# A change to a kernel

A Trainium2 kernel in raw Bass. Each change is traced through the code before it is run; then its result is given, and at the end why.

## The inputs

From the reference program:

~~~python
D_MODEL = 1024
BATCH = 1
SEQ = 512
DEPTH = 1
CHUNK = 64
D_MIX = D_MODEL
D_POOL = D_MIX // 2
D_LRU = D_MIX - D_POOL
POOL_WINDOWS = (2, 4, 8, 16)
POOL_GROUPS = len(POOL_WINDOWS)
POOL_GW = D_POOL // POOL_GROUPS
LRU_HEADS = 8
LRU_HD = D_LRU // LRU_HEADS
CONV_W = 4
LRU_C = 8.0
PEER_HEADS = 8
PEER_NKEYS = 128
PEER_N = PEER_NKEYS * PEER_NKEYS
PEER_DKEY = 256
PEER_TOPK = 16
PEER_BLOCK = 128
LN_EPS = 1e-5
ALPHA = (2.0 * DEPTH) ** 0.25
BETA = (8.0 * DEPTH) ** -0.25
kernel_name = "hybrid_pool_rglru_peer_deepnorm_adaln"
_drawn_inputs = setup_inputs
def setup_inputs(seed: int = 0) -> dict:
    key = jax.random.key(seed)
    ks = jax.random.split(key, 32)
    f32 = jnp.float32
    D = D_MODEL
    L = DEPTH
    def nrm(k, shape, s):
        return jax.random.normal(k, shape, f32) * s
    gate_slots = jnp.repeat(jnp.array([0.0, 0.0, 1.0, 0.0, 0.0, 1.0], f32), D)
    a_c = jax.random.uniform(ks[15], (L, D_LRU), f32, 0.9, 0.999)
    a0 = a_c ** (1.0 / LRU_C)
    return {
        "x": nrm(ks[0], (BATCH, SEQ, D), 1.0),
        "c": nrm(ks[1], (BATCH, D), 1.0),
        "ln0_g": 1.0 + nrm(ks[2], (D,), 0.02),
        "ln0_b": nrm(ks[3], (D,), 0.02),
        "ada_w": nrm(ks[4], (L, D, 6 * D), 0.2 * D ** -0.5),
        "ada_b": gate_slots + nrm(ks[5], (L, 6 * D), 0.02),
        "w_in": nrm(ks[6], (L, D, D_POOL + 2 * D_LRU), D ** -0.5),
        "pool_w": nrm(ks[7], (L, POOL_GROUPS, POOL_GW, POOL_GW), POOL_GW ** -0.5),
        "pool_scale": 1.0 + nrm(ks[8], (L, D_POOL), 0.02),
        "conv_w": nrm(ks[9], (L, CONV_W, 1, D_LRU), CONV_W ** -0.5),
        "conv_b": nrm(ks[10], (L, D_LRU), 0.02),
        "lru_wa": nrm(ks[11], (L, LRU_HEADS, LRU_HD, LRU_HD), LRU_HD ** -0.5),
        "lru_ba": nrm(ks[12], (L, LRU_HEADS, LRU_HD), 0.02),
        "lru_wx": nrm(ks[13], (L, LRU_HEADS, LRU_HD, LRU_HD), LRU_HD ** -0.5),
        "lru_bx": nrm(ks[14], (L, LRU_HEADS, LRU_HD), 0.02),
        "lru_lambda": jnp.log(a0) - jnp.log1p(-a0),
        "w_out": nrm(ks[16], (L, D_MIX, D), BETA * D_MIX ** -0.5),
        "ln1_g": 1.0 + nrm(ks[17], (L, D), 0.02),
        "ln1_b": nrm(ks[18], (L, D), 0.02),
        "peer_wq": nrm(ks[19], (L, D, PEER_HEADS * PEER_DKEY), D ** -0.5),
        "peer_k1": nrm(ks[20], (L, PEER_NKEYS, PEER_DKEY // 2), (PEER_DKEY // 2) ** -0.5),
        "peer_k2": nrm(ks[21], (L, PEER_NKEYS, PEER_DKEY // 2), (PEER_DKEY // 2) ** -0.5),
        "peer_u": nrm(ks[22], (L, PEER_N, D), D ** -0.5),
        "peer_v": nrm(ks[23], (L, PEER_N, D), BETA),
        "ln2_g": 1.0 + nrm(ks[24], (L, D), 0.02),
        "ln2_b": nrm(ks[25], (L, D), 0.02),
    }
def setup_inputs(seed=0):
    import zlib
    import numpy as np
    out = dict(_drawn_inputs(seed))
    spreads = {}
    factors = {'lru_ba': 19.445, 'lru_bx': 5.725, 'ln2_g': 8.167, 'ln2_b': 8.021, 'pool_scale': 2.791}
    for name, (base, spread) in spreads.items():
        noise = np.random.default_rng([zlib.crc32(name.encode()), seed]).standard_normal(out[name].shape)
        drawn = base * np.exp(spread * noise) if base else spread * noise
        out[name] = __import__('jax').numpy.asarray(drawn.astype(out[name].dtype))
    for name, factor in factors.items():
        out[name] = (out[name] * factor).astype(out[name].dtype)
    return out
~~~

## The kernel

This version passes the check below. Parts that the changes do not touch are left out, as marked.

~~~python
from contextlib import ExitStack
import concourse.bass as bass
from concourse import mybir
from concourse.alu_op_type import AluOpType as ALU
F32 = mybir.dt.float32
F32R = mybir.dt.float32r
F16 = mybir.dt.float16
U32 = mybir.dt.uint32
I32 = mybir.dt.int32
ACT = mybir.ActivationFunctionType
AX = mybir.AxisListType
P = 128
D = 1024
KD = D // P
S = 512
TB = S // P
DENSE = TB - 1
SD = DENSE * P
# ... lines 19 to 23 left out
H = 8
DK = 256
NK = 128
K = 16
PICKS = H * K
CHUNK_C = 512
# ... lines 30 to 33 left out
    (("wq", 0), 0), (("wq", 1), 3), (("wq", 2), 1), (("wq", 3), 2))
BY_VECTOR = (6, 6, 6, 5)
NSPLIT = len(BY_VECTOR)
MOD_UPPER = 64
# ... lines 38 to 44 stand in the diff
LN_EPS = 1e-5
ALPHA = 2.0 ** 0.25
LRU_C = 8.0
DROPPED = -3.0e38
PAD_P = max(WINDOWS)
PAD_C = 4
NT = NK
GT = 2
RT = 2 * GT
OUTS = 2 * DENSE
NGROUP = NT // GT
PER = 4
# ... lines 57 to 65 stand in the diff
STEPS = DENSE * 2 * 4
BATCH = PAIRS * TOK
# ... lines 68 to 74 stand in the diff
_n = 0
for _name, _w in (("c", 8), ("ada_b", 48), ("ln0_g", 8), ("ln0_b", 8), ("ln1_g", 8), ("ln1_b", 8),
                  ("pool_scale", 4), ("conv_b", 4), ("lru_ba", 4), ("lru_bx", 4), ("lam", 4),
                  ("conv_w", 16)):
# ... lines 79 to 81 left out
ROWS = ("ln0_g", "ln0_b", "ln1_g", "ln1_b", "ln2_g", "ln2_b", "gate1_b", "gate2_b")
FIN_PARTS = ((slice(0, D),),) * (DENSE - 1) + ((slice(0, D // 2), slice(D // 2, D)),) + ((slice(0, D),),)
BANKS_X = (2, 3, 4, 5, 6)
BANKS_R = (4, 5, 6, 2, 4, 5, 6, 4)
# ... lines 86 to 97 stand in the diff
AT_EXP = T_TURN - 2
AT_TURN = KD - 2
C_ID, C_IOTA, C_ONE, C_MEAN, C_EPS, C_CNT = 0, P, 2 * P, 3 * P, 3 * P + 1, 3 * P + 2
NCONST = C_CNT + NG * PAD_P
class Chain:
    def __init__(self, eng, sem, reg=None, per=0):
        self.eng, self.sem, self.reg, self.per, self.n = eng, sem, reg, per, 0
    def link(self, ins):
        ins.then_inc(self.sem, 1)
        self.n += 1
        self.eng.wait_ge(self.sem, self.n if self.reg is None else self.reg * self.per + self.n)
def build(nc, x, cols, rows, consts, ada_w, w_in, w_out, wq, pool_w, wa, wx, k1t, k2t, ut, u, v, out):
    ctx = ExitStack()
    with ctx:
        def sb(name, shape, dt=F32):
            return ctx.enter_context(nc.sbuf_tensor(name, shape, dt))
        def sem(name):
            return ctx.enter_context(nc.semaphore(name))
        gates = nc.dram_tensor("gates_dram", [NT // 2, P, NST, 2 * STAGE_T], F32, kind="Internal").ap()
        x_dram = nc.dram_tensor("x_between_dram", [TB, P, D], F32, kind="Internal").ap()
        early = nc.dram_tensor("early_dram", [T_EARLY, P, SD], F32, kind="Internal").ap()
        bank = [ctx.enter_context(nc.psum_tensor(f"bank{i}", [P, 512], F32)) for i in range(8)]
        row_g = sb("row_g", [P, D])
        row_b = sb("row_b", [P, D])
        row_gate = sb("row_gate", [P, D])
# ... lines 123 to 134 left out
        before = ExitStack()
        ARENA = 23552
        wbuf = before.enter_context(nc.sbuf_tensor("wbuf", [P, SLOTS * KD * CHUNK_C], F32))
        arena = before.enter_context(nc.sbuf_tensor("arena", [P, ARENA], F32))
# ... lines 139 to 143 left out
        v_raw = sb("v_raw", [P, RT, D])
        first_rows = sb("first_rows", [P, 2, D])
        gate_in = sb("gate_in", [P, 2, NST, 2, STAGE_T])
# ... lines 147 to 158 left out
        w_raw = sb("w_raw", [P, 2 * GT, SD])
# ... lines 160 to 163 left out
        ones = cst[:, C_ONE:C_ONE + P]
# ... lines 165 to 176 left out
        def carve(spec):
            at, got = 0, []
# ... lines 179 to 201 left out
        part = arena[:, ARENA - 2 * CHUNK_C:].rearrange("p (b n) -> p b n", b=2)
# ... lines 203 to 227 left out
        def last_v(j):
            return tuple(t[:, 4 * j:4 * j + 4, :].rearrange("p (m k) n -> p m (k n)", m=2) for t in (h_hi, h_lo))
        def last_w(j):
            return tuple(t.rearrange("p g k e -> p (g k e)")[:, 2 * j * SD:2 * (j + 1) * SD]
                         .rearrange("p (m n) -> p m n", m=2) for t in (u_hi, u_lo))
        s_x = [sem(f"x_landed{n}") for n in range(TB)]
        s_piece = [sem(f"piece_landed{n}") for n in range(SLOTS)]
        s_u = [sem(f"u_landed{n}") for n in range(RT)]
        s_v = [sem(f"v_pair_landed{n}") for n in range(2)]
        s_g = [sem(f"gate_pair_landed{n}") for n in range(2)]
        s_early = [sem(f"early_landed{n}") for n in range(2)]
        s_spill = [sem(f"early_stored{n}") for n in range(GT)]
        s_cst, s_col, s_rows, s_gatew, s_keys, s_out = (
# ... lines 241 to 246 stand in the diff
         s_poolev, s_conv, s_gmm, s_sig, s_absl, s_expl, s_decay, s_a, s_th, s_bsq, s_sqrt,
         s_lru, s_part, s_gatein, s_rowg, s_ymm, s_yres, s_x0mul, s_x0) = (
            sem(n) for n in (
# ... lines 250 to 255 left out
        (s_hmean, s_centre, s_qmm, s_qev, s_smm, s_sev, s_routed, s_e1e2, s_qsd,
         s_shift, s_exp, s_wt, s_hot, s_scmm, s_scev) = (
            sem(n) for n in (
# ... lines 259 to 262 left out
        s_hhi, s_hlo, s_uhi, s_ulo, s_vhi, s_vlo, s_whi, s_wlo, s_keyof = (
            sem(n) for n in ("h_hi_ready", "h_lo_ready", "u_hi_ready", "u_lo_ready", "v_hi_ready", "v_lo_ready",
                             "weighted_hi_ready", "weighted_lo_ready", "key_table_ready"))
        s_amm, s_act, s_w, s_vmm, s_acc, s_zacc, s_fsd, s_frs = (
            sem(n) for n in ("expert_summed", "expert_gelu", "expert_weighted", "value_summed", "value_added",
                             "picked_zeroed", "final_sd_ready", "final_times_gain"))
        s_fin = [sem(f"output{n}_ready") for n in range(TB)]
        s_wthi, s_wtlo = sem("weights_hi_ready"), sem("weights_lo_ready")
        s_onehot = sem("index_onehots_ready")
        s_first = sem("first_weights_landed")
        s_ada3 = sem("half_of_last_scale_landed")
        s_vg = sem("last_values_gated")
        s_xs, s_xb, s_xl = sem("residual_stored"), sem("residual_back"), sem("last_residual_back")
        s_rows_of = [sem(f"picked_rows_landed{n}") for n in range(NBUF)]
        s_pick, s_used, s_hnmm, s_hnat, s_dotg, s_pickg = (
            sem(n) for n in ("picks_ready", "picked_rows_used", "natural_h_summed", "natural_h_ready", "dots_gelu",
                             "picks_weighted"))
        s_evict = sem("closing_bank_read")
        s_cv, s_cl, s_cs, s_cg, s_cf, s_ff = (sem(n) for n in ("vector_step", "route_step", "softmax_step",
# ... lines 282 to 305 left out
        def weights(n):
# ... lines 307 to 309 left out
            at = (h % 2) * DK + half * P
# ... lines 311 to 316 left out
        def _(sp):
# ... lines 318 to 334 left out
            def load_u(i, c):
                tile = i * RT + (c + RT)
                sp.wait_ge(s_ulo, i * RT + (c + 1))
                sp.dma_start(u_raw[:, c % RT:c % RT + 1], ut[bass.ds(tile, 1)]
                             .rearrange("a p k n -> p a k n")).then_inc(s_u[c % RT], 16)
            def store_early(i, c):
                tile = i * RT + c
                sp.wait_ge(s_act, i * RT + (c + 1))
                sp.dma_start(early[bass.ds(tile, 1)].rearrange("a p n -> p a n"),
                             gelu_out[:, c % GT:c % GT + 1, :]).then_inc(s_spill[c % GT], 16)
# ... lines 345 to 347 left out
            with sp.Fori(0, X_STORE) as i:
                for s in range(RT):
                    load_u(i, s)
                    store_early(i, s)
            sp.wait_ge(s_x0, 2 * TB)
            sp.dma_start(x_dram.rearrange("t p d -> p t d"), xt[:, :, :]).then_inc(s_xs, 16)
            with sp.Fori(X_STORE, T_RANK // RT) as i:
                for s in range(RT):
                    load_u(i, s)
# ... lines 357 to 373 stand in the diff
            def load_gates(i, c):
                sp.dma_start(gate_in[:, c % 2:c % 2 + 1].rearrange("p a b j t -> p a (b j t)"),
                             gates[bass.ds(i * PER + c, 1)].rearrange("a p b n -> p a (b n)")
                             ).then_inc(s_g[c % 2], 16)
# ... lines 378 to 403 stand in the diff
                if late:
                    load_u(i, T_EARLY + c)
                sp.wait_ge(s_vlo, i * PER + (c + 1))
                load_v(i, c + 2)
                sp.wait_ge(s_w, i * PER + (c + 1))
                load_gates(i, c + 2)
                sp.wait_ge(s_wlo, i * PER + (c + 1))
                load_early(i, c + 2)
            for c in range(PER):
                load_pair(0, c)
            with sp.Fori(1, LOOPS) as i:
                for c in range(PER):
                    load_pair(i, c)
            for c in range(CLOSE):
                load_pair(LOOPS, c, False)
            sp.wait_ge(s_used, 2 * PICKS)
            sp.dma_start(x_last, x_dram[XB]).then_inc(s_xl, 16)
            sp.wait_ge(s_ulo, NT)
            sp.dma_start(x_back[:, 0:DENSE, :], x_dram[0:DENSE].rearrange("t p d -> p t d")).then_inc(s_xb, 16)
# ... lines 423 to 428 left out
            sp.wait_ge(s_out, 16 * sum(len(parts) for parts in FIN_PARTS))
        @block.gpsimd
        def _(pool):
# ... lines 432 to 435 left out
            def load_gate_bias(name):
                r = ROWS.index(name)
                pool.dma_start(row_gate[:, :], rows[r:r + 1, :].to_broadcast([P, D])).then_inc(s_gatein, 16)
            for buf in (zp[:, :, 0:PAD_P], pa[:, :, 0:PAD_P], pb[:, :, 0:PAD_P], zx[:, :, 0:PAD_C], wab, wxb):
                pool.memset(buf, 0.0).then_inc(s_zero, 1)
            def affine(n):
# ... lines 442 to 447 left out
                else:
                    pool.wait_ge(s_x0mul, tb + 1)
                    pool.tensor_tensor(xt[:, tb, :], xt[:, tb, :], row_b[:, :], ALU.add).then_inc(s_x0, 1)
# ... lines 451 to 486 left out
            def split_u(i, c):
                pool.wait_ge(s_uhi, i * RT + (c + 1))
                pool.tensor_tensor(u_lo[:, c % GT], u_raw[:, c % RT], u_hi[:, c % GT].bitcast(F32), ALU.subtract
                                   ).then_inc(s_ulo, 1)
            split_u(0, 0)
            split_u(0, 1)
            pool.wait_ge(s_wtlo, NZ + 2 * H)
            for n in range(2 * TB):
                split_u(0, GT + n)
                affine(n)
            with pool.Fori(2 * TB // RT, T_RANK // RT - 1) as i:
                for s in range(RT):
                    split_u(i, GT + s)
            for n in range(T_RANK - RT, T_RANK - 2):
                split_u(0, GT + n)
            pool.wait_ge(s_x0, 2 * TB)
            load_rows("ln2_g", "ln2_b")
            def fetch(n):
                of, k = (u, v_rows)[n // PICKS], n % PICKS
                if n >= NBUF:
                    pool.wait_ge(s_used, n - NBUF + 1)
                pool.indirect_dma_start(row_buf(n), None, of, bass.IndirectOffsetOnAxis(ap=pick_at[:, k:k + 1], axis=0)
                                        ).then_inc(s_rows_of[n % NBUF], 16)
# ... lines 510 to 515 stand in the diff
            for n in range(2, 2 * PICKS):
                fetch(n)
        @block.scalar
        def _(act):
# ... lines 520 to 525 left out
            def root_of_variance(nth, tb):
                act.wait_ge(s_aggr, TB * nth + tb + 1)
# ... lines 528 to 647 left out
            def hi_u(i, c):
                act.wait_ge(s_u[c % RT], i * 16 + 16 * (c // RT + 1))
                if c >= GT or not isinstance(i, int):
                    act.wait_ge(s_amm, i * RT + (c - (GT - 1)))
# ... lines 652 to 662 stand in the diff
            queries(0, 0, 0, True)
            queries(0, 1, 1, True)
            scores(0)
            for h in range(2, H):
# ... lines 667 to 669 left out
            hi_u(0, 0)
            hi_u(0, 1)
            scores(H - 2)
            rank_tiles(0, GT)
            scores(H - 1)
            rank_tiles(GT, AT_VAR)
# ... lines 676 to 679 left out
            rank_tiles(AT_EXP, T_TURN - 1)
            for n, (dst, scale) in enumerate(((i1T, 1.0), (i2T, 1.0), (wT[:, 0:2 * P], GATE_UP),
                                              (wT[:, 2 * P:SD], GATE_UP))):
                act.wait_ge(s_scmm, n + 1)
                src_at = (slice(0, SD), slice(0, SD), slice(0, 2 * P), slice(2 * P, SD))[n]
# ... lines 685 to 687 left out
                act.activation(dst[:, 0:SD // BATCH] if n < 2 else dst, made, ACT.Copy, scale=scale).then_inc(s_scev, 1)
            early_gelu(0, T_TURN - 1, BANKS_RANK)
            for n in range(T_TURN, T_RANK):
                early_gelu(0, n, BANKS_SCATTER)
            for step in range(STEPS):
                b = step // 4 % 2
                if step % 4 == 0:
                    act.wait_ge(s_stage[b], 16 * (step // 8 + 1))
                for q in range(4):
                    act.wait_ge(s_scmm, 4 + step * 4 + q + 1)
                    at = step % 4 * 16 + 4 * q
# ... lines 699 to 711 stand in the diff
                if c >= 2 or not isinstance(i, int) or i > 0:
                    act.wait_ge(s_wlo, i * PER + (c - 1))
                act.activation(w_raw[:, c % 2 * 2 + 1, :], bank[BANKS_SCATTER[c % 2]][:, 0:SD], ACT.Gelu_apprx_tanh
                               ).then_inc(s_act, 1)
            def hi_w(i, c):
                act.wait_ge(s_w, i * PER + (c + 1))
                if c >= 2 or not isinstance(i, int) or i > 0:
                    act.wait_ge(s_vmm, i * PER + (c - 1))
                act.activation(w_hi[:, c % 2], w_raw[:, c % 2 * 2:c % 2 * 2 + 2, :], ACT.Copy).then_inc(s_whi, 1)
            def prepare(i, c):
                hi_v(i, c + 1)
                late_gelu(i, c + 1)
                hi_u(i, T_EARLY + c + 3)
                hi_w(i, c + 1)
            for n in range(T_STORE):
                early_gelu(0, T_RANK + T_SCATTER + n, BANKS_SCATTER)
                if n == AT_NATURAL + 1:
                    act.wait_ge(s_part, 11)
# ... lines 730 to 739 stand in the diff
            for c in range(PER):
                prepare(0, c)
            with act.Fori(1, AT_GELU) as i:
                for c in range(PER):
                    prepare(i, c)
            act.wait_ge(s_used, PICKS)
            act.activation(pick_g[:, :], dots[:, :], ACT.Gelu_apprx_tanh).then_inc(s_dotg, 1)
            with act.Fori(AT_GELU, LOOPS) as i:
                for c in range(PER):
                    prepare(i, c)
            prepare(LOOPS, 0)
            late_gelu(LOOPS, 2)
            late_gelu(LOOPS, 3)
            act.wait_ge(s_ff, 1)
            act.activation(sd[:, XB:XB + 1], mv[:, XB, 1:2], ACT.Sqrt, bias=eps).then_inc(s_fsd, 1)
            act.wait_ge(s_amm, NT)
            for j in range(CLOSE):
                act.wait_ge(s_vg, j + 1)
                act.activation(last_v(j)[0], v_raw[:, 2 * j:2 * j + 2, :], ACT.Copy).then_inc(s_vhi, 1)
            for j in range(CLOSE):
                act.wait_ge(s_w, NGROUP - CLOSE + j + 1)
                act.activation(last_w(j)[0], w_raw[:, 2 * j:2 * j + 2, :], ACT.Copy).then_inc(s_whi, 1)
# ... lines 762 to 765 left out
        def _(pe):
            def modulation(j):
                pe.wait_ge(s_part, j + 1)
                if j in GATE_PIECES:
                    mm = pe.matmul(bank[GATE_BANKS[j]][:, :], ones, part[:, j % 2, :], start=True, stop=True)
                else:
                    at = 4 * j + (MOD_UPPER if j < NSPLIT else 0)
                    for m in range(4):
                        mm = pe.matmul(bank[7][:, at + m:at + m + 1], part[:, j % 2, m * P:(m + 1) * P],
                                       ones[:, 0:1], start=True, stop=True)
                mm.then_inc(s_modmm, 1)
# ... lines 777 to 843 left out
            pe.wait_ge(s_rowg, 2)
# ... lines 845 to 918 left out
            def scores(par, h, first, var_at):
# ... lines 920 to 922 left out
                for tb in range(TB):
                    for half in range(2):
                        at = (tb % 2) * DK + half * NK
# ... lines 926 to 946 left out
            def expert_inputs(i, c, b, free, chunks=range(KD)):
                if 0 in chunks:
                    pe.wait_ge(s_ulo, i * RT + (c + 1))
                    if free is not None:
                        pe.wait_ge(s_act, free)
                for k in chunks:
                    mm = thrice(bank[b][:, 0:SD], k, KD, ((u_hi[:, c % GT, k, :], u_lo[:, c % GT, k, :]),
                                                          (h_hi[:, k, 0:SD], h_lo[:, k, 0:SD])))
                if KD - 1 in chunks:
                    mm.then_inc(s_amm, 1)
# ... lines 957 to 969 left out
            for n, (m, blocks) in enumerate(((e1, range(DENSE)), (e2, range(DENSE)), (wt, range(2)),
                                             (wt, range(2, DENSE)))):
                if n == 1:
                    pe.wait_ge(s_act, T_TURN - 1)
# ... lines 974 to 976 left out
            def scatter(step):
                for q in range(4):
                    n, b = step * 2 + q // 2, (step * 2 + q // 2) % BUFS
                    pe.wait_ge(s_hot, n + 1)
                    pe.wait_ge(s_scev, step * 4 + q + 1)
                    for t in range(4):
                        pair, at = divmod(4 * (q % 2) + t, TOK)
                        pe.matmul(bank[q][:, t * P:(t + 1) * P], onehot[b][:, 1, pair, :, at],
                                  gate[b][:, 0, pair, :, at], start=True, stop=False)
                        mm = pe.matmul(bank[q][:, t * P:(t + 1) * P], onehot[b][:, 1, pair, :, at],
                                       gate[b][:, 1, pair, :, at], start=False, stop=True)
                    mm.then_inc(s_scmm, 1)
            expert_inputs(0, T_TURN - 1, BANKS_RANK[(T_TURN - 1) % GT], None, range(AT_TURN, KD))
            for c in range(T_TURN, T_RANK):
# ... lines 991 to 999 stand in the diff
                    pe.wait_ge(s_scev, 4 + SD // 4)
                    for k in range(KD):
                        at = bank[2 + k // 4][:, k % 4 * P:(k % 4 + 1) * P]
                        pe.matmul(at, h_hi[:, k, SD:].bitcast(F32), ident, start=True, stop=False)
# ... lines 1004 to 1012 stand in the diff
                o = 2 * (t.start // P) + half
                return thrice(bank[o][:, :], 0 if first else 1, 2 if last else 3, ((wh[:, t], wl[:, t]), (vh[:, d], vl[:, d])))
            def pair_of(q, j):
                return tuple(of[:, q, j, 0:SD] for of in (w_hi, w_lo)), tuple(of[:, q, j, :] for of in (v_hi, v_lo))
            def pair(i, c):
                expert_inputs(i, T_EARLY + c + 1, BANKS_SCATTER[(c + 1) % 2], i * RT + (T_EARLY + c))
                pe.wait_ge(s_wlo, i * PER + (c + 1))
                pe.wait_ge(s_vlo, i * PER + (c + 1))
                for t in range(DENSE):
                    for half in range(2):
                        for j in range(2):
                            w_of, v_of = pair_of(c % 2, j)
                            mm = values(w_of, v_of, t, half, isinstance(i, int) and i + c + j == 0, False)
# ... lines 1026 to 1035 stand in the diff
                expert_inputs(0, T_EARLY + c, BANKS_SCATTER[c % 2], T_EARLY + c - 1)
            pe.wait_ge(s_wlo, NGROUP - CLOSE)
            pe.wait_ge(s_vlo, NGROUP - CLOSE)
            for o in range(OUTS):
# ... lines 1040 to 1054 left out
        def _(ve):
# ... lines 1056 to 1062 left out
            def normalise(nth, tb):
                ve.wait_ge(s_sd, TB * nth + tb + 1)
                link(ve.reciprocal(rstd[:, tb:tb + 1], sd[:, tb:tb + 1]))
                ve.wait_ge(s_aggr, TB * nth + tb + 1)
                ve.tensor_scalar(xt[:, tb, :], xt[:, tb, :], mv[:, tb, 0:1], rstd[:, tb:tb + 1],
                                 ALU.subtract, ALU.mult).then_inc(s_ln, 1)
            def partial_modulation(j, chunks=range(KD)):
                if 0 in chunks:
                    if j == NSPLIT - 1:
                        ve.wait_ge(s_ada3, 16)
                    elif j < GATE_PIECES[2]:
                        wait_piece(ve, "ada", j)
                    else:
                        ve.wait_ge(s_late[j - GATE_PIECES[2]], 16)
                    if j >= 2:
                        ve.wait_ge(s_modmm, j - 1)
                src_of = piece("ada", j) if j < GATE_PIECES[2] else late_ada[j - GATE_PIECES[2]]
                end = BY_VECTOR[j] if j < NSPLIT else KD
                for k in chunks:
                    if j == NSPLIT - 1 and k == KD // 2:
                        wait_piece(ve, "ada", j)
                    if k == 0:
                        link(ve.tensor_scalar(part[:, j % 2, :], src_of[:, k, :], silu_c[:, k:k + 1],
                                              None, ALU.mult))
                        continue
                    last = ve.scalar_tensor_tensor(out=part[:, j % 2, :], in0=src_of[:, k, :],
                                                   scalar=silu_c[:, k:k + 1], in1=part[:, j % 2, :],
                                                   op0=ALU.mult, op1=ALU.add)
                    if k < end - 1:
# ... lines 1092 to 1101 stand in the diff
            def read_mod(a, b, pieces):
                ve.wait_ge(s_modmm, pieces)
                o = COLS["ada_b"][0]
                link(ve.tensor_tensor(mod[:, a:b], bank[7][:, a:b], col[:, o + a:o + b], ALU.add))
            def scales(shift, scale, g, b, out_scale, out_bias):
                ve.scalar_tensor_tensor(out=out_scale, in0=mod[:, scale:scale + 8], scalar=1.0, in1=vec(g),
                                        op0=ALU.add, op1=ALU.mult)
                link(ve.scalar_tensor_tensor(out=out_bias, in0=mod[:, scale:scale + 8], scalar=1.0, in1=vec(b),
                                             op0=ALU.add, op1=ALU.mult))
                ve.tensor_tensor(out_bias, out_bias, mod[:, shift:shift + 8], ALU.add).then_inc(s_sc, 1)
            def low_input(stage_of, banks, scale, bias, chunks=range(KD)):
                base = KD * stage_of
                ve.wait_ge(s_sc, stage_of + 1)
                for k in chunks:
                    full = h_full[:, k % 4, :]
                    ve.wait_ge(s_hhi, base + k + 1)
                    if k % 2 == 0:
                        if base + k >= 4:
                            ve.wait_ge(s_hlo, base + k - 3)
                        ve.tensor_scalar(full, bank[banks[k % len(banks)]][:, :], scale[:, k:k + 1],
                                         bias[:, k:k + 1], ALU.mult, ALU.add).then_inc(s_hfull_v, 1)
# ... lines 1123 to 1170 left out
            def convolve(channels):
                for t in range(CONV_W - 1):
                    for c in channels:
# ... lines 1174 to 1177 left out
                        last = ve.scalar_tensor_tensor(out=xc[:, c, :], in0=shifted, scalar=vec("conv_w", 4 * t + c),
                                                       in1=xc[:, c, :], op0=ALU.mult, op1=ALU.add)
# ... lines 1180 to 1185 left out
            low_weights_of(4)
            partial_modulation(5)
            convolve((0, 1))
# ... lines 1189 to 1195 stand in the diff
                ve.wait_ge(s_sig, 2 * c + 2)
                last = ve.tensor_tensor(xc[:, c, :], gi[:, c, :], xc[:, c, :], ALU.mult)
            link(last)
# ... lines 1199 to 1203 left out
            for c in range(4):
                ve.wait_ge(s_th, c + 1)
                ve.scalar_tensor_tensor(out=gi[:, c, :], in0=gi[:, c, :], scalar=1.0, in1=gr[:, c, :],
                                        op0=ALU.add, op1=ALU.mult).then_inc(s_bsq, 1)
            ve.wait_ge(s_zev, 8)
            bufs = (zp, pa, pb, pa, pb)
            def window_sums(n):
                a, b, w = bufs[n], bufs[n + 1], WINDOWS[n]
                link(ve.tensor_tensor(b[:, n:, PAD_P:], a[:, n:, PAD_P:], a[:, n:, PAD_P - w // 2:PAD_P - w // 2 + S],
                                      ALU.add))
# ... lines 1214 to 1242 left out
            def affine(tb):
# ... lines 1244 to 1247 left out
                ve.tensor_tensor(xt[:, tb, :], xt[:, tb, :], row_b[:, :], ALU.add).then_inc(s_x0, 1)
# ... lines 1249 to 1259 left out
            def last_residual():
                tb = TB - 1
                ve.wait_ge(s_x0, tb + 1)
                for half in range(2):
# ... lines 1264 to 1266 left out
                    ve.tensor_tensor(y_gated[:, n % 4, :], bank[n % Y_BANKS][:, :],
                                     row_gate[:, half * 512:(half + 1) * 512], ALU.mult).then_inc(s_yres, 1)
# ... lines 1269 to 1281 left out
            def residual(tb):
                ve.wait_ge(s_x0, tb + 1)
                for half in range(2):
                    n = 2 * tb + half
                    ve.wait_ge(s_ymm, n + 1)
                    ve.tensor_tensor(y_gated[:, n % 4, :], bank[n % Y_BANKS][:, :],
                                     row_gate[:, half * 512:(half + 1) * 512], ALU.mult).then_inc(s_yres, 1)
# ... lines 1289 to 1296 left out
            ve.wait_ge(s_rowg, 2)
# ... lines 1298 to 1331 left out
            step = Chain(ve, s_cl).link
            def route(h):
# ... lines 1334 to 1363 left out
                ve.tensor_reduce(e2[:, :, h * K:(h + 1) * K], eb, AX.X, ALU.add).then_inc(s_e1e2, 1)
# ... lines 1365 to 1390 left out
            ve.wait_ge(s_scev, 4)
            for b in range(2):
                ve.sem_inc(s_stage[b], 16)
# ... lines 1394 to 1400 left out
            def split_u(i, c):
                ve.wait_ge(s_uhi, i * RT + (c + 1))
                ve.tensor_tensor(u_lo[:, c % GT], u_raw[:, c % RT], u_hi[:, c % GT].bitcast(F32), ALU.subtract
                                 ).then_inc(s_ulo, 1)
# ... lines 1405 to 1413 left out
            split = T_RANK
            for step in range(STEPS):
                index_onehots(2 * step)
                if step == 0:
                    gate_onehots(0)
                    index_onehots(1)
                else:
# ... lines 1421 to 1431 stand in the diff
                ve.wait_ge(s_act, T_EARLY + c + 1)
                made = w_raw[:, c % 2 * 2:c % 2 * 2 + 2, :].rearrange("p j (b t) -> p j b t", b=NST)
# ... lines 1434 to 1439 stand in the diff
                ve.wait_ge(s_whi, c + 1)
                ve.tensor_tensor(w_lo[:, c % 2, :, 0:SD], w_raw[:, c % 2 * 2:c % 2 * 2 + 2, :], w_hi[:, c % 2].bitcast(F32),
                                 ALU.subtract).then_inc(s_wlo, 1)
            done = [0]
            def picks(count):
                for n in range(done[0], done[0] + count):
                    k, rows_of = n % PICKS, row_buf(n)
                    ve.wait_ge(s_rows_of[n % NBUF], 16 * (n // NBUF + 1))
                    if n == 0:
                        ve.wait_ge(s_hnat, 2)
                    if n < PICKS:
                        ve.scalar_tensor_tensor(out=rows_of, in0=rows_of, scalar=1.0, in1=h_nat[:, :], op0=ALU.mult,
                                                op1=ALU.mult, accum_out=dots[:, k:k + 1]).then_inc(s_used, 1)
                        continue
                    if n == PICKS:
                        ve.wait_ge(s_pickg, 1)
                        ve.wait_ge(s_zacc, 1)
                    else:
                        ve.wait_ge(s_used, n)
# ... lines 1459 to 1479 stand in the diff
            for c in range(split, early_end):
                split_u(0, c)
                n = c - split
                if n == 0:
                    partial_modulation(10, range(KD // 2))
                if n == 1:
# ... lines 1486 to 1496 stand in the diff
            lo_w(0)
            for c in range(PER * LOOPS):
                prepare(c)
# ... lines 1500 to 1505 stand in the diff
            c = PER * LOOPS
            gate_values(0)
            lo_v(c + 1)
            weigh(c + 1)
            split_u(0, T_EARLY + c + 3)
# ... lines 1511 to 1515 left out
            def final_times_gain(x_of, tb, nth):
                ve.wait_ge(s_ff, nth + 1)
                ve.scalar_tensor_tensor(out=x_of, in0=x_of, scalar=mv[:, tb, 0:1], in1=row_g[:, :],
                                        op0=ALU.subtract, op1=ALU.mult).then_inc(s_frs, 1)
            def final_output(x_of, tb, nth):
                ve.wait_ge(s_fsd, nth + 1)
                link(ve.reciprocal(rstd[:, tb:tb + 1], sd[:, tb:tb + 1]))
                ve.wait_ge(s_frs, nth + 1)
# ... lines 1524 to 1527 left out
            ve.wait_ge(s_used, 2 * PICKS)
# ... lines 1529 to 1536 left out
            for j in range(CLOSE):
                hi, lo = last_v(j)
                ve.wait_ge(s_vhi, NGROUP - CLOSE + j + 1)
                ve.tensor_tensor(lo, v_raw[:, 2 * j:2 * j + 2, :], hi.bitcast(F32), ALU.subtract).then_inc(s_vlo, 1)
            for j in range(CLOSE):
                hi, lo = last_w(j)
                ve.wait_ge(s_whi, NGROUP - CLOSE + j + 1)
                ve.tensor_tensor(lo, w_raw[:, 2 * j:2 * j + 2, :], hi.bitcast(F32), ALU.subtract).then_inc(s_wlo, 1)
            def evict(o):
                ve.wait_ge(s_vmm, PER * LOOPS + o + 1)
# ... lines 1547 to 1560 left out
            for tb in range(DENSE):
                for half in range(2):
                    o = 2 * tb + half
                    piece_x = x_back[:, tb, halves[half]]
                    ve.wait_ge(s_vmm, PER * LOOPS + OUTS + o + 1)
# ... lines 1566 to 1615 left out
~~~

## The check

Each version is built for the chip and then run in the instruction-level simulator with its race detector on. The run must end, and the outputs must be finite and agree with the reference within bounds. A version can fail by a data race, a semaphore race, a deadlock, NaN or inf, wrong values, a read of memory that it has not written, or a refusal by the build. The simulator fills memory that was never written with NaN and refuses most reads of bytes that still belong to an earlier tile.

## Change 1, to the kernel above

~~~diff
--- before.py
+++ after.py
@@ -38,7 +38,7 @@
 SPARE_N = 3 * P
 SPARE_FIRST, SPARE_ADA, SPARE_Z, SPARE_Q = 12, 2, 6, 5
 GATE_PIECES = (4, 5, 10, 11)
-GATE_BANKS = {4: 6, 5: 5, 10: 0, 11: 1}
+GATE_BANKS = {4: 6, 5: 5}
 SLOTS = 4
 CAND_A = 4 * K
 CAND = CAND_A + (K - 4) * 4
@@ -57,9 +57,10 @@
 LOOPS = NGROUP // PER - 1
 CLOSE = 2
 NBUF = 6
-AT_GELU = 7
-SLOT_PAIRS = 4
-EXTRA_FROM = PER * AT_GELU - (PICKS - SLOT_PAIRS * PER * AT_GELU)
+AT_GELU = 8
+GATE_ROWS = 3
+PICKS_AT = ((0, 0, 1, 1) + tuple(4 + c % 2 for c in range(PER, PER * AT_GELU))
+            + tuple(4 + (c % 2 or c in (34, 46)) for c in range(PER * AT_GELU, PER * LOOPS)))
 DH = D // 2
 TOK = 2
 PAIRS = 4
@@ -68,7 +69,7 @@
 BUFS = 4
 STAGE_T = 64
 NST = SD // STAGE_T
-T_TURN, T_RANK, T_SCATTER, T_STORE = 35, 36, 20, 8
+T_TURN, T_RANK, T_SCATTER, T_STORE = 35, 36, STEPS, 4
 T_EARLY = T_RANK + T_SCATTER + T_STORE
 GATE_UP = 2.0 ** 15
 COLS = {}
@@ -86,12 +87,10 @@
 NZ = 12
 Z_BANKS = 4
 Y_BANKS = 7
-FIRST_V = 2
-AT_NATURAL = 3
-FIRST_HI = T_STORE - 2
-AT_GATE2 = T_STORE - 1
+AT_NATURAL = 1
 X_STORE = 4
 LAST_STORE = tuple(slice(a, a + NT // 8) for a in range(0, NT // 2, NT // 8))
+assert sum(PICKS_AT[:PER * AT_GELU]) == PICKS and sum(PICKS_AT) == 2 * PICKS
 BANKS_RANK = (7, 1)
 BANKS_SCATTER = (7, 6)
 AT_VAR = 12
@@ -241,6 +240,8 @@
             sem(n) for n in ("cst_landed", "col_landed", "rows_landed", "gatew_landed", "keys_landed",
                              "out_stored"))
         s_stage = [sem(f"stage_stored{n}") for n in range(2)]
+        s_last = [sem(f"last_gates_stored{n}") for n in range(len(LAST_STORE))]
+        s_grow = sem("late_gate_block_summed")
         s_late = [sem(f"late_ada_landed{n}") for n in range(2)]
         s_tap = sem("last_tap_ready")
         (s_zero, s_silu, s_modmm, s_sc, s_aggr, s_sd, s_ln, s_tr, s_hfull_v, s_hfull_a, s_zmm, s_zev, s_poolmm, s_pooly,
@@ -357,17 +358,12 @@
                     store_early(i, s)
             sp.wait_ge(s_xs, 16)
             sp.dma_start(late_ada[0], ada_w[10]).then_inc(s_late[0], 16)
-            def store_gates(i, b, pairs):
+            def store_gates(i, b, pairs, done):
                 sp.dma_start(gates[pairs, :, i * 2 + b:i * 2 + b + 1, :].rearrange("g p a n -> p g a n"),
                              stage[b].rearrange("p (g j a) t -> p g a (j t)", j=2, a=1)[:, pairs]
-                             ).then_inc(s_stage[b], 16)
-            for n in range(T_SCATTER):
-                load_u(0, T_RANK + n)
-                half = n * NST // T_SCATTER
-                if (n + 1) * NST // T_SCATTER > half:
-                    sp.wait_ge(s_scev, 4 + (half + 1) * STAGE_T // 4)
-                    store_gates(half // 2, half % 2, slice(0, NT // 2) if half < NST - 1 else LAST_STORE[0])
-                store_early(0, T_RANK + n)
+                             ).then_inc(done, 16)
+            def store_last(n):
+                store_gates(DENSE - 1, 1, LAST_STORE[n], s_last[n])
             def load_v(i, c):
                 sp.dma_start(v_raw[:, c % 2 * 2:c % 2 * 2 + 2, :], v[bass.ds(i * 8 + 2 * c, 2)].rearrange("a p n -> p a n")
                              ).then_inc(s_v[c % 2], 16)
@@ -378,26 +374,51 @@
             def load_early(i, c):
                 sp.dma_start(w_raw[:, c % 2 * 2:c % 2 * 2 + 1, :], early[bass.ds(i * PER + c, 1)]
                              .rearrange("a p n -> p a n")).then_inc(s_early[c % 2], 16)
+            def load_v(i, c):
+                sp.dma_start(v_raw[:, c % 2 * 2:c % 2 * 2 + 2, :], v[bass.ds(i * 8 + 2 * c, 2)].rearrange("a p n -> p a n")
+                             ).then_inc(s_v[c % 2], 16)
+            def load_gates(i, c):
+                sp.dma_start(gate_in[:, c % 2:c % 2 + 1].rearrange("p a b j t -> p a (b j t)"),
+                             gates[bass.ds(i * PER + c, 1)].rearrange("a p b n -> p a (b n)")
+                             ).then_inc(s_g[c % 2], 16)
+            def load_early(i, c):
+                sp.dma_start(w_raw[:, c % 2 * 2:c % 2 * 2 + 1, :], early[bass.ds(i * PER + c, 1)]
+                             .rearrange("a p n -> p a n")).then_inc(s_early[c % 2], 16)
+            for n in range(T_SCATTER):
+                load_u(0, T_RANK + n)
+                half = n * NST // T_SCATTER
+                if (n + 1) * NST // T_SCATTER > half:
+                    sp.wait_ge(s_scev, 4 + (half + 1) * STAGE_T // 4)
+                    if half < NST - 1:
+                        store_gates(half // 2, half % 2, slice(0, NT // 2), s_stage[half % 2])
+                    else:
+                        store_last(0)
+                store_early(0, T_RANK + n)
+                if n == T_SCATTER - 2:
+                    sp.wait_ge(s_stage[0], 16 * (DENSE + 1))
+                    load_v(0, 0)
+            load_u(0, T_RANK + T_SCATTER)
+            store_last(2)
+            store_early(0, T_RANK + T_SCATTER)
+            load_u(0, T_RANK + T_SCATTER + 1)
+            store_last(1)
+            store_early(0, T_RANK + T_SCATTER + 1)
+            load_u(0, T_RANK + T_SCATTER + 2)
+            sp.wait_ge(s_last[0], 16)
+            load_gates(0, 0)
+            sp.wait_ge(s_part, 11)
+            load_early(0, 0)
+            store_early(0, T_RANK + T_SCATTER + 2)
+            load_u(0, T_RANK + T_SCATTER + 3)
+            load_v(0, 1)
+            store_last(3)
+            load_gates(0, 1)
+            load_early(0, 1)
+            store_early(0, T_RANK + T_SCATTER + 3)
             sp.wait_ge(s_scmm, 4 + SD // 4)
             sp.dma_start(late_ada[1], ada_w[11]).then_inc(s_late[1], 16)
-            for s in range(T_STORE):
-                load_u(0, T_RANK + T_SCATTER + s)
-                store_early(0, T_RANK + T_SCATTER + s)
-                if 0 < s + 1 < len(LAST_STORE):
-                    store_gates(DENSE - 1, 1, LAST_STORE[s + 1])
-                if s == FIRST_V:
-                    sp.wait_ge(s_stage[0], 16 * (DENSE + 1))
-                    load_v(0, 0)
-                if s == FIRST_V + 1:
-                    load_v(0, 1)
-                if s == FIRST_V + 4:
-                    sp.wait_ge(s_stage[1], 16 * (DENSE + len(LAST_STORE)))
-                    sp.wait_ge(s_part, 11)
-                    load_early(0, 0)
-                    load_gates(0, 0)
-                if s == FIRST_V + 5:
-                    load_gates(0, 1)
-                    load_early(0, 1)
+            for n in range(1, len(LAST_STORE)):
+                sp.wait_ge(s_last[n], 16)
             for s in range(GT):
                 sp.wait_ge(s_spill[s], 16 * T_EARLY // GT)
             def load_pair(i, c, late=True):
@@ -510,6 +531,7 @@
             v_rows = v.rearrange("t p d -> (t p) d")
             pool.wait_ge(s_pick, 1)
             pool.wait_ge(s_stage[0], 16 * (DENSE + 1))
+            pool.wait_ge(s_w, 1)
             for n in range(2):
                 fetch(n)
             pool.wait_ge(s_part, 12)
@@ -652,11 +674,11 @@
                 act.activation(u_hi[:, c % GT], u_raw[:, c % RT], ACT.Copy).then_inc(s_uhi, 1)
             def early_gelu(i, c, banks):
                 act.wait_ge(s_amm, i * RT + (c + 1))
+                hi_u(i, c + GT)
                 if c >= GT or not isinstance(i, int):
                     act.wait_ge(s_spill[c % GT], i * 32 + 16 * (c // GT))
                 act.activation(gelu_out[:, c % GT, :], bank[banks[c % GT]][:, 0:SD], ACT.Gelu_apprx_tanh
                                ).then_inc(s_act, 1)
-                hi_u(i, c + GT)
             def rank_tiles(a, b):
                 for n in range(a, b):
                     early_gelu(0, n, BANKS_RANK)
@@ -699,13 +721,13 @@
                     dst = stage[b][:, :, at:at + 4].rearrange("p i t -> p t i")
                     act.activation(dst, bank[q][:, :].rearrange("p (t i) -> p t i", t=4), ACT.Copy,
                                    scale=1.0 / GATE_UP).then_inc(s_scev, 1)
-                done = (step + 1) * T_SCATTER // STEPS
-                if done > step * T_SCATTER // STEPS:
-                    early_gelu(0, T_RANK + done - 1, BANKS_SCATTER)
+                early_gelu(0, T_RANK + step, BANKS_SCATTER)
             def hi_v(i, c):
                 act.wait_ge(s_v[c % 2], i * 32 + 16 * (c // 2 + 1))
                 if c >= 2 or not isinstance(i, int) or i > 0:
                     act.wait_ge(s_vmm, i * PER + (c - 1))
+                else:
+                    act.wait_ge(s_last[c], 16)
                 act.activation(v_hi[:, c % 2], v_raw[:, c % 2 * 2:c % 2 * 2 + 2, :], ACT.Copy).then_inc(s_vhi, 1)
             def late_gelu(i, c):
                 act.wait_ge(s_amm, i * PER + (T_EARLY + c + 1))
@@ -730,10 +752,7 @@
                     for half in range(2):
                         act.wait_ge(s_hnmm, half + 1)
                         act.activation(h_nat[:, half * DH:(half + 1) * DH], bank[2 + half][:, :], ACT.Copy).then_inc(s_hnat, 1)
-                if n == FIRST_HI:
-                    act.wait_ge(s_stage[1], 16 * (DENSE + len(LAST_STORE)))
-                    hi_v(0, 0)
-            act.wait_ge(s_stage[0], 16 * (DENSE + 1))
+            hi_v(0, 0)
             late_gelu(0, 0)
             hi_u(0, T_EARLY + 2)
             hi_w(0, 0)
@@ -991,9 +1010,8 @@
                 expert_inputs(0, c, BANKS_SCATTER[c % GT], c - (GT - 1))
             for step in range(STEPS):
                 scatter(step)
-                for at in range(step * KD * T_SCATTER // STEPS, (step + 1) * KD * T_SCATTER // STEPS):
-                    c, k = T_RANK + at // KD, at % KD
-                    expert_inputs(0, c, BANKS_SCATTER[c % GT], c - (GT - 1), range(k, k + 1))
+                c = T_RANK + step
+                expert_inputs(0, c, BANKS_SCATTER[c % GT], c - (GT - 1))
             for c in range(T_RANK + T_SCATTER, T_EARLY):
                 expert_inputs(0, c, BANKS_SCATTER[c % GT], c - (GT - 1))
                 if c == T_RANK + T_SCATTER + AT_NATURAL:
@@ -1004,9 +1022,11 @@
                         mm = pe.matmul(at, h_lo[:, k, SD:].bitcast(F32), ident, start=False, stop=True)
                         if k % 4 == 3:
                             mm.then_inc(s_hnmm, 1)
-                if c == T_RANK + T_SCATTER + AT_GATE2:
-                    modulation(10)
-                    modulation(11)
+            def late_gate_block(g):
+                pe.wait_ge(s_part, 11 + g // 4)
+                pe.wait_ge(s_act, T_EARLY + g + 3)
+                pe.matmul(bank[BANKS_SCATTER[g % 2]][:, SD:], ones, part[:, g // 4, g % 4 * P:(g % 4 + 1) * P],
+                          start=True, stop=True).then_inc(s_grow, 1)
             def values(w_of, v_of, t, half, first, last):
                 (wh, wl), (vh, vl) = w_of, v_of
                 t, d = slice(t * P, (t + 1) * P), slice(half * DH, (half + 1) * DH)
@@ -1026,10 +1046,13 @@
                 mm.then_inc(s_vmm, 1)
             expert_inputs(0, T_EARLY, BANKS_SCATTER[0], T_EARLY - 1)
             pe.wait_ge(s_hnat, 2)
-            pe.wait_ge(s_rowg, 4)
-            for c in range(PER):
-                pair(0, c)
-            with pe.Fori(1, LOOPS) as i:
+            for n in range(GATE_ROWS * PER):
+                if 3 <= n < 11:
+                    pe.wait_ge(s_rowg, 2 + n - 2)
+                pair(n // PER, n % PER)
+                if 1 <= n < 9:
+                    late_gate_block(n - 1)
+            with pe.Fori(GATE_ROWS, LOOPS) as i:
                 for c in range(PER):
                     pair(i, c)
             for c in range(PER * LOOPS + 1, NGROUP):
@@ -1092,10 +1115,10 @@
                         link(last)
                 if end - 1 in chunks:
                     last.then_inc(s_part, 1)
-            def add_gate_row(nth):
-                ve.wait_ge(s_gatein, 16 * (nth + 1))
+            def add_gate_row():
+                ve.wait_ge(s_gatein, 16)
                 for b in range(2):
-                    j = GATE_PIECES[2 * nth + b]
+                    j = GATE_PIECES[b]
                     ve.wait_ge(s_modmm, j + 1)
                     part_row = row_gate[:, b * 512:(b + 1) * 512]
                     ve.tensor_tensor(part_row, part_row, bank[GATE_BANKS[j]][:, :], ALU.add).then_inc(s_rowg, 1)
@@ -1189,7 +1212,7 @@
             low_weights_of(5)
             convolve((2, 3))
             low_weights_of(6)
-            add_gate_row(0)
+            add_gate_row()
             partial_modulation(6)
             low_weights_of(7)
             for c in range(4):
@@ -1421,11 +1444,10 @@
                     index_onehots(2 * step + 1)
                     gate_onehots(2 * step)
                 gate_onehots(2 * step + 1)
-                if (split - T_RANK) * STEPS * 2 <= (2 * step + 3) * T_SCATTER:
-                    if split == T_RANK:
-                        ve.wait_ge(s_ulo, split)
-                    split_u(0, split)
-                    split += 1
+                if step == 0:
+                    ve.wait_ge(s_ulo, split)
+                split_u(0, split)
+                split += 1
             def weigh(c):
                 ve.wait_ge(s_early[c % 2], 16 * (c // 2 + 1))
                 ve.wait_ge(s_g[c % 2], 16 * (c // 2 + 1))
@@ -1434,6 +1456,8 @@
                 ve.tensor_tensor(made, made, gate_in[:, c % 2].rearrange("p b j t -> p j b t"), ALU.mult).then_inc(s_w, 1)
             def lo_v(c):
                 ve.wait_ge(s_vhi, c + 1)
+                if c < 2:
+                    ve.wait_ge(s_last[2 + c], 16)
                 ve.tensor_tensor(v_lo[:, c % 2], v_raw[:, c % 2 * 2:c % 2 * 2 + 2, :], v_hi[:, c % 2].bitcast(F32),
                                  ALU.subtract).then_inc(s_vlo, 1)
             def lo_w(c):
@@ -1459,21 +1483,31 @@
                     ve.scalar_tensor_tensor(out=picked[:, :], in0=rows_of, scalar=pick_g[:, k:k + 1], in1=picked[:, :],
                                             op0=ALU.mult, op1=ALU.add).then_inc(s_used, 1)
                 done[0] += count
+            def add_late_gate_block(g):
+                part_row = row_gate[:, g * P:(g + 1) * P]
+                ve.wait_ge(s_gatein, 32)
+                ve.wait_ge(s_grow, g + 1)
+                ve.tensor_tensor(part_row, part_row, bank[BANKS_SCATTER[g % 2]][:, SD:], ALU.add).then_inc(s_rowg, 1)
             def prepare(c):
+                n = PICKS_AT[c]
                 if c == AT_GELU * PER:
                     lo_v(c + 1)
                     ve.wait_ge(s_dotg, 1)
                     ve.tensor_tensor(pick_g[:, :], pick_g[:, :], pick_w[:, :], ALU.mult).then_inc(s_pickg, 1)
                     picks(2)
                 else:
-                    picks(1)
+                    picks(1 if n else 0)
                     lo_v(c + 1)
-                    picks(1)
+                    picks(1 if n > 1 else 0)
                 weigh(c + 1)
-                picks(1)
+                picks(1 if n > 2 else 0)
                 split_u(0, T_EARLY + c + 3)
-                picks(2 if EXTRA_FROM <= c < AT_GELU * PER else 1)
+                picks(max(n - 3, 0))
                 lo_w(c + 1)
+                if c in (1, 2):
+                    partial_modulation(11, range((c - 1) * KD // 2, c * KD // 2))
+                if 2 <= c < 10:
+                    add_late_gate_block(c - 2)
             ve.wait_ge(s_scmm, 4 + SD // 4)
             link = Chain(ve, s_cg).link
             early_end = T_EARLY + 2
@@ -1486,11 +1520,6 @@
                     partial_modulation(10, range(KD // 2, KD))
                     ve.wait_ge(s_part, 11)
                     ve.memset(picked[:, :], 0.0).then_inc(s_zacc, 1)
-                if n == 4:
-                    partial_modulation(11, range(KD // 2))
-                if n == 5:
-                    partial_modulation(11, range(KD // 2, KD))
-            add_gate_row(1)
             lo_v(0)
             weigh(0)
             split_u(0, T_EARLY + 2)
@@ -1500,6 +1529,7 @@
             halves = (slice(0, DH), slice(DH, D))
             def gate_values(j):
                 ve.wait_ge(s_v[j], 16 * (NGROUP // 2))
+                ve.wait_ge(s_rowg, 10)
                 pair_v = v_raw[:, 2 * j:2 * j + 2, :]
                 ve.tensor_tensor(pair_v, pair_v, row_gate[:, :].unsqueeze(1).to_broadcast([P, 2, D]), ALU.mult
                                  ).then_inc(s_vg, 1)
~~~

### Trace

1. Hunks in order.
- Constants: `GATE_BANKS` loses pieces 10 and 11. `AT_GELU` goes 7 to 8, and `GATE_ROWS` and `PICKS_AT` are new. `T_SCATTER` is 24, `T_STORE` 4, `AT_NATURAL` 1.
- Semaphores: four `s_last` and one `s_grow`.
- SP: three helpers defined twice, `stage[1]`'s last stores on `s_last`, and the loads of `v_raw`, `gate_in`, `w_raw`, `late_ada[1]` reordered.
- Pool: a wait on `s_w`.
- ACT: `hi_u` before the gelu, one gelu per scatter step, new waits in `hi_v`, and the `s_stage` waits removed.
- PE: whole `expert_inputs` per step, `late_gate_block` on banks 7 and 6, and the first 12 pairs unrolled.
- Vector: splits per step, `add_late_gate_block`, `partial_modulation(11)` inside `prepare`, picks by table, and a wait in `gate_values`.

2. Counts. STEPS = 3*2*4 = 24, so T_EARLY = 36+24+4 = 64, as before. `PICKS_AT` for c=0..31 is 2 + 14*4 + 14*5 = 128. For c=32..59 it is 14*5 + 14*4 + 2 = 128. At c=32, n=4: `picks(2)`, 1, then max(1,0) = 1, total 4. For n=5 elsewhere: 1+1+1+2. Both assertions hold, and ACT's `s_used` 128 is reached in Vector's `prepare(31)`, which needs only ACT trips up to 31. The second definitions of the loaders equal the first.

3. Scatter phase: can the four engines block? At step s PE runs `scatter(s)` and then `expert_inputs(0, 36+s)`, needing `s_ulo` 37+s. Vector makes that split after step s's one-hots. The split needs `hi_u(36+s)`, issued in `early_gelu(34+s)`, two ACT steps earlier. With `hi_u(0, c+2)` now before the spill wait, it asks `s_amm` c+1, already met, and tile c+2, loaded by `load_u(0, c-2)`, which precedes `store_early(0, c-2)` on SP. At s=0 tile 36 comes from gelu 34; at s=23 tile 59 comes from gelu 57. The spill wait for gelu c asks stores up to c-2, whose own wait is `s_act` c-1. No cycle.

4. Stage stores. `half = n//4`; at n=3, `s_scev` 20 equals the end of step 3. `s_stage[0]` gets 16 from Vector plus three stores, 64 = 16*(DENSE+1). `s_stage[1]` gets 16 plus two, 48, and ACT's greatest wait is 16*(20//8+1) = 48. The fifth half uses `s_last[0..3]`, one DMA per semaphore, so no two transfers share a count. Parts 1 to 3 are issued after SP saw `s_scev` 100, so `stage[1]` is complete.

5. Does `load_gates(0, 0)` read rows still being stored? Group 0 and group 1 are in slice 0:16, covered by `s_last[0]`. Halves 0, 2 and 4 are covered by `s_stage[0]` 64. Halves 1 and 3 were waited by ACT at step 20, before the `s_scev` 100 that SP waited on. Groups 2 and later follow `sp.wait_ge(s_last[n], 16)`. Ordered.

6. Tail of SP. `store_early(60..63)` wait `s_act` 61..64. `sp.wait_ge(s_part, 11)` needs `partial_modulation(10)`, done by Vector at c=60 and 61, whose splits need gelu 58 and 59. ACT's n=2 natural-h step needs `s_hnmm`, made by PE at c=61 after `s_scev` 100. Gelu 62 and 63 need stores 60 and 61, both issued. Then `late_ada[1]` is loaded, wanted only in `prepare(1)` and `prepare(2)`. `s_spill` ends at 16*32 each. No cycle.

7. The removed ACT wait on `s_stage[0]`: is `late_gelu(0, 0)` or `hi_w` still behind it? `hi_v(0, 0)` waits `s_v[0]` 16, and SP issued `load_v(0, 0)` only after `s_stage[0]` 64. The order passes through. `hi_v` 0 and 1 wait `s_last[0]` and `[1]`; `lo_v` waits `s_last[2]` and `[3]`. One v buffer half is 2*1024 = 2048 words, and a stage quarter is 32*64 = 2048, so a quarter-by-quarter overlay fits. The declarations that fix the overlay are left out.

8. New PSUM writes. `late_gate_block(g)` follows `pair(g+1)`, whose `expert_inputs(T_EARLY+g+2)` filled the same bank g%2. It waits `s_act` T_EARLY+g+3, the end of `late_gelu(g+2)`, so ACT's read is over. The Trainium skill says a first matmul clears written bits over the whole bank for the quadrants, not data. The expert group there is finished and the next one starts afresh, so no sum is lost. The output has 128 columns at 384:512, within the bank, with `ones` and `part` as in `modulation`.

9. Vector's read and bank reuse. `add_late_gate_block(g)` waits `s_grow` g+1 and reads bank g%2. PE's next write to that bank is in `pair(g+3)`. At n=g+3 it waits `s_rowg` 2+n-2 = g+3, that is the two old increments plus g+1. For g=0: n=3, value 3. For g=7: n=10, value 10. In between PE and ACT use the other bank. No conflict.

10. Can these waits deadlock? Vector `prepare(c)` waits for block c-2, which PE runs after `pair(c-1)`; that pair needs `s_wlo` c, from `prepare(c-2)`. The block needs `late_gelu(c)`, in ACT `prepare(c-1)`, whose `s_wlo` c-1 is earlier. `pair(c+1)` needs the end of Vector `prepare(c)`, including `lo_w(c+1)`, hence ACT `hi_w(c+1)`, hence expert T_EARLY+c+1 from `pair(c)`, already issued. `s_part` 12 comes at the end of `prepare(2)`, before block 4 is needed at c=6. Closed.

11. `part` and `row_gate`. `partial_modulation(10)` and `(11)` wait `s_modmm` 9 and 10; pieces 0..9 still give 10, so dropping the last two modulations starves neither. Block g reads `part[:, g//4]` after `s_part` 11 or 12 and lands at `row_gate` columns g*128. Bias arrival is `s_gatein` 32. `gate_values` waits `s_rowg` 10. `part` now lives until block 7, and it sits at the tail of `arena`, entered in `before`. Whether a later buffer takes those words is in lines left out.

12. Picks. `fetch(0)` and `fetch(1)` wait `s_w` 1, from `weigh(0)`, which needs no pick. They are used at c=2 and 3. `fetch(2)` waits `s_part` 12, finished in `prepare(2)`, and pick 2 is consumed in `prepare(4)`. No cycle.

13. PE pairs with integer `i`: `i + c + j == 0` is true only for the first value matmul, so i=1 and 2 do not restart sums. `pe.Fori(GATE_ROWS, LOOPS)` continues at 3. Banks 0 to 5 are freed by `s_scev` 100 and `s_hnat` 2; the dropped `s_rowg` 4 wait guarded only the gate rows in banks 0 and 1, now unused.

14. Weighing. No printed line gives a fault. The riskiest new access is `late_gate_block`'s write beside expert sums in banks 7 and 6, closed by `pe.wait_ge(s_act, T_EARLY + g + 3)` and `pe.wait_ge(s_rowg, 2 + n - 2)`. The remaining doubt is a data race through hidden overlays: `part` living longer, `load_v(0, 0)` moved before the last scatter step, and `load_gates(0, 0)` moved before `s_part` 11. The forecast is a pass.

Verdict before the run: it passes the check (chance of passing: 71 in 100).

### Result

The version passed the check. It also gave the right result on a Trainium2 chip.

## Why change 1 passed

A near version failed with a data race:

~~~text
PsumBankConflict: PSUM bank conflict (core 0): PE WRITE(bank6) and the earlier DVE READ(bank6) both use PSUM bank 6, partitions 0-31, and nothing orders them: the earlier instruction is DVE instruction #1081 and engine PE is only synchronized with DVE instructions through #1071.
Prior Instruction I-9234 : DVE TensorTensor wait:S[late_gate_block_summed]>=1 out=[dt.float32@row_gate_set:[[1024, 128], [1, 128]]] in=[dt.float32@row_gate_set:[[1024, 128], [1, 128]], dt.float32@bank6_set+384:[[512, 128], [1, 128]]] op=AluOpType.add  update:S[gate_rows_ready]++1
[cut]
~~~

From that version to this one:

~~~diff
--- before.py
+++ after.py
@@ -1025,8 +1025,6 @@
             def late_gate_block(g):
                 pe.wait_ge(s_part, 11 + g // 4)
-                pe.wait_ge(s_act, T_EARLY + PER + g + 2)
-                if g >= 2:
-                    pe.wait_ge(s_rowg, 2 + g - 1)
-                pe.matmul(bank[BANKS_SCATTER[(g + 1) % 2]][:, SD:], ones, part[:, g // 4, g % 4 * P:(g % 4 + 1) * P],
+                pe.wait_ge(s_act, T_EARLY + g + 3)
+                pe.matmul(bank[BANKS_SCATTER[g % 2]][:, SD:], ones, part[:, g // 4, g % 4 * P:(g % 4 + 1) * P],
                           start=True, stop=True).then_inc(s_grow, 1)
             def values(w_of, v_of, t, half, first, last):
@@ -1049,10 +1047,10 @@
             expert_inputs(0, T_EARLY, BANKS_SCATTER[0], T_EARLY - 1)
             pe.wait_ge(s_hnat, 2)
-            for c in range(PER):
-                pair(0, c)
-            for i in range(1, GATE_ROWS):
-                for c in range(PER):
-                    pair(i, c)
-                    late_gate_block((i - 1) * PER + c)
+            for n in range(GATE_ROWS * PER):
+                if 3 <= n < 11:
+                    pe.wait_ge(s_rowg, 2 + n - 2)
+                pair(n // PER, n % PER)
+                if 1 <= n < 9:
+                    late_gate_block(n - 1)
             with pe.Fori(GATE_ROWS, LOOPS) as i:
                 for c in range(PER):
@@ -1490,5 +1488,5 @@
                 ve.wait_ge(s_gatein, 32)
                 ve.wait_ge(s_grow, g + 1)
-                ve.tensor_tensor(part_row, part_row, bank[BANKS_SCATTER[(g + 1) % 2]][:, SD:], ALU.add).then_inc(s_rowg, 1)
+                ve.tensor_tensor(part_row, part_row, bank[BANKS_SCATTER[g % 2]][:, SD:], ALU.add).then_inc(s_rowg, 1)
             def prepare(c):
                 n = PICKS_AT[c]
@@ -1509,6 +1507,6 @@
                 if c in (1, 2):
                     partial_modulation(11, range((c - 1) * KD // 2, c * KD // 2))
-                if PER < c <= PER + 2 * 4:
-                    add_late_gate_block(c - PER - 1)
+                if 2 <= c < 10:
+                    add_late_gate_block(c - 2)
             ve.wait_ge(s_scmm, 4 + SD // 4)
             link = Chain(ve, s_cg).link
~~~

The easiest place to break is the bank shared by a late gate block and the expert sums. Block g writes `bank[BANKS_SCATTER[g % 2]][:, SD:]`, Vector reads it in `add_late_gate_block(g)`, and the next PE write there is `expert_inputs` inside `pair(g+3)`. The line `pe.wait_ge(s_rowg, 2 + n - 2)` stands before that pair. At n = g+3 it asks g+3, which is the two halves of the early gate row plus blocks 0 to g, so the read is done.

The near version had its `s_rowg` wait inside `late_gate_block`, after `pair(i, c)`. Block g there followed pair g+4, whose `expert_inputs` had already written the bank that block g-2's add was reading. The wait then came one write too late, and blocks 6 and 7 had no such wait after them. The `s_wlo` waits do not help: entering pair g+4, PE had waited only up to `lo_w(g+3)`, made in Vector's `prepare(g+2)`, while the add of block g-2 stood at the end of `prepare(g+3)`. The message agrees: the read waits `late_gate_block_summed` and PE was synchronized only through #1071, short of #1081. The PE write is likely that `expert_inputs`; the message does not print it. The rule, that two engines on one bank and partitions must be ordered, is in the message and the Trainium skill's PSUM page.

The trace in hindsight. The forecast was right. Step 9 decided it: it took the next write to the same bank, `pair(g+3)`, and matched its `s_rowg` value g+3 to block g; g=0 gives 3 and g=7 gives 10, both recounted. Step 8 correctly cleared the gelu's read, and step 10 the cycle.

Step 4 is false in "The fifth half uses `s_last[0..3]`": `half < NST - 1` fails at index 5, the sixth of six halves. Its other counts hold.

Steps 7 and 11 rested on left-out overlay declarations. Step 13 partly rested on other left-out lines: the printed waits `s_scev` and `s_hnat` speak for banks 0 to 3, while the last uses of banks 4 and 5 are left out. The pass settles those doubts for the check; the chip run gave a right result.

To carry over. When one engine's result is parked in spare columns of a PSUM bank that another stream refills, find the next write to that bank and check that the wait for the reader stands before that write, for the last block as well, and not merely before the next parked result.
